# A change to a kernel

A Trainium2 kernel in Tile. Each change is traced through the code before it is run; then its result is given, and at the end why.

## The inputs

From the reference program:

~~~python
D_MODEL = 1024
BATCH = 1
SEQ = 1024
DEPTH = 2
N_MIXERS = 2
HG_HEADS = 8
HG_DK = D_MODEL // HG_HEADS
HG_DV = D_MODEL // HG_HEADS
HG_KDIM = HG_HEADS * HG_DK
HG_VDIM = HG_HEADS * HG_DV
HG_CHUNK = 64
N_HGRN = (DEPTH + 1) // 2
LRU_WIDTH = D_MODEL
LRU_BLOCKS = 4
LRU_BW = LRU_WIDTH // LRU_BLOCKS
CONV_WIDTH = 4
LRU_C = 8.0
N_LRU = DEPTH // 2
D_FF = ((8 * D_MODEL // 3 + 255) // 256) * 256
EPS = 1e-6
kernel_name = "hgrn2_rglru_interleaved_trunk"
_drawn_inputs = setup_inputs
def setup_inputs(seed: int = 0) -> dict:
    key = jax.random.key(seed)
    ks = jax.random.split(key, 24)
    f32 = jnp.float32
    D = D_MODEL
    def nrm(k, shape, fan_in):
        return jax.random.normal(k, shape, f32) * (fan_in ** -0.5)
    x = jax.random.normal(ks[0], (BATCH, SEQ, D), f32)
    norm_mix = 1.0 + 0.02 * jax.random.normal(ks[1], (DEPTH, D), f32)
    norm_ffn = 1.0 + 0.02 * jax.random.normal(ks[2], (DEPTH, D), f32)
    norm_final = 1.0 + 0.02 * jax.random.normal(ks[3], (D,), f32)
    hgrn_w_in = nrm(ks[4], (N_HGRN, D, 2 * HG_KDIM + 2 * HG_VDIM), D)
    hgrn_lb = 0.1 * jax.random.normal(ks[5], (N_HGRN + 1, HG_KDIM), f32)
    hgrn_norm = 1.0 + 0.02 * jax.random.normal(ks[6], (N_HGRN, HG_DV), f32)
    hgrn_w_out = nrm(ks[7], (N_HGRN, HG_VDIM, D), HG_VDIM)
    lru_w_in = nrm(ks[8], (N_LRU, D, 2 * LRU_WIDTH), D)
    lru_conv_w = nrm(ks[9], (N_LRU, CONV_WIDTH, LRU_WIDTH), CONV_WIDTH)
    lru_conv_b = 0.01 * jax.random.normal(ks[10], (N_LRU, LRU_WIDTH), f32)
    lru_wa = nrm(ks[11], (N_LRU, LRU_BLOCKS, LRU_BW, LRU_BW), LRU_BW)
    lru_ba = 0.01 * jax.random.normal(ks[12], (N_LRU, LRU_WIDTH), f32)
    lru_wx = nrm(ks[13], (N_LRU, LRU_BLOCKS, LRU_BW, LRU_BW), LRU_BW)
    lru_bx = 0.01 * jax.random.normal(ks[14], (N_LRU, LRU_WIDTH), f32)
    a0 = jax.random.uniform(ks[15], (N_LRU, LRU_WIDTH), f32, 0.9, 0.999)
    s = a0 ** (1.0 / LRU_C)
    lru_lambda = jnp.log(s) - jnp.log1p(-s)
    lru_w_out = nrm(ks[16], (N_LRU, LRU_WIDTH, D), LRU_WIDTH)
    ffn_w_in = nrm(ks[17], (DEPTH, D, 2 * D_FF), D)
    ffn_w_out = nrm(ks[18], (DEPTH, D_FF, D), D_FF)
    return {"x": x, "norm_mix": norm_mix, "norm_ffn": norm_ffn, "norm_final": norm_final,
            "hgrn_w_in": hgrn_w_in, "hgrn_lb": hgrn_lb, "hgrn_norm": hgrn_norm, "hgrn_w_out": hgrn_w_out,
            "lru_w_in": lru_w_in, "lru_conv_w": lru_conv_w, "lru_conv_b": lru_conv_b,
            "lru_wa": lru_wa, "lru_ba": lru_ba, "lru_wx": lru_wx, "lru_bx": lru_bx,
            "lru_lambda": lru_lambda, "lru_w_out": lru_w_out,
            "ffn_w_in": ffn_w_in, "ffn_w_out": ffn_w_out}
def setup_inputs(seed=0):
    import zlib
    import numpy as np
    out = dict(_drawn_inputs(seed))
    spreads = {}
    factors = {'norm_ffn': 2.933,
     'norm_final': 27.164,
     'hgrn_lb': 6.736,
     'hgrn_norm': 4.136,
     'lru_ba': 200.0,
     'lru_bx': 64.0,
     'lru_conv_b': 8.0,
     'lru_wa': 3.044}
    for name, (base, spread) in spreads.items():
        noise = np.random.default_rng([zlib.crc32(name.encode()), seed]).standard_normal(out[name].shape)
        drawn = base * np.exp(spread * noise) if base else spread * noise
        out[name] = __import__('jax').numpy.asarray(drawn.astype(out[name].dtype))
    for name, factor in factors.items():
        out[name] = (out[name] * factor).astype(out[name].dtype)
    return out
~~~

## The kernel

This version passes the check below. Parts that the changes do not touch are left out, as marked.

~~~python
import math
from contextlib import ExitStack
import concourse.bass as bass
import concourse.tile as tile
from concourse import mybir
from concourse.masks import make_identity
from concourse._compat import with_exitstack
F32 = mybir.dt.float32
F32R = mybir.dt.float32r
I32 = mybir.dt.int32
U8 = mybir.dt.uint8
AF = mybir.ActivationFunctionType
ALU = mybir.AluOpType
P = 128
H = 512
EPS = 1e-6
GELU_C = 0.7978845608028654
N_ST, N_OUT = 7000.0, 1500.0
N_T = 1000.0
BLO = "010"
DELAY = {
    "n10": (12000.0, 8000.0),
    "n11": (34000.0, 4000.0),
    "n20": (7000.0, 3000.0),
    "n21": (7000.0, 3000.0),
    "n30": (12000.0, 8000.0),
    "n31": (34000.0, 4000.0),
}
TAILS = (1, 3)
GRP = 4
LASTO = ((0, 0), None, (1, 0), None, (0, 1), (1, 1))
G_PL = 5500.0
LATE = 1
LASTC = 2
N_F, N_G = 2000.0, 2000.0
XC = 8, 0
Q1, Q2, Q3, Q4 = 4000.0, 600.0, 9000.0, 4
W_AT = (4, 6)
AHEAD = 3
NBT = 1
BT = ("F", "slab")
WL = "01000"
G_LV, G_PK, G_PU, G_PO, LAG = 1300.0, 1000.0, 1500.0, 5500.0, 1000.0
@with_exitstack
def tile_trunk(
    ctx: ExitStack,
    tc: tile.TileContext,
    x: bass.AP,
    norm_mix: bass.AP,
# ... lines 50 to 67 left out
):
    nc = tc.nc
    _, S, D = x.shape
    KT = D // P
    NHALF = S // H
    CPH = H // P
    DFF = ffn_w_out.shape[1]
    NH = hgrn_w_in.shape[2] // (4 * P)
    NB = lru_wa.shape[1]
    cp = ctx.enter_context(tc.tile_pool(name="const", bufs=1))
    sp = ctx.enter_context(tc.tile_pool(name="work", bufs=2))
    ps = ctx.enter_context(tc.tile_pool(name="psum", bufs=8, space=bass.MemoryType.PSUM))
    dp = ctx.enter_context(tc.tile_pool(name="spill", bufs=1, space=bass.MemoryType.DRAM))
    keep = tc.keep_in_program_order
    fix = [True]
    def ordered(f):
        def g(*args, **kwargs):
            ins = f(*args, **kwargs)
            return keep(ins) if fix[0] else ins
        return g
    tt = ordered(nc.vector.tensor_tensor)
# ... lines 89 to 94 left out
    BUFS = {"slab": 57, "x": 16, "raw": 6, "whi": 6, "wlo": 6, "F": 1}
    def t2k(tag, name, dtype=F32):
        return sp.tile([P, H], dtype, tag=tag, name=name, bufs=BUFS.get(tag, 2))
    def slab(name, dtype=F32):
        return t2k("slab", name, dtype)
    def psb(name):
        return ps.tile([P, H], F32, tag="p", name=name, bufs=8)
    def pe(ins):
        return keep(ins)
    ident = cp.tile([P, P], F32, name="ident")
    make_identity(nc, ident[:])
    ones = cp.tile([P, P], F32, name="ones")
    nc.vector.memset(ones[:], 1.0)
    identi = cp.tile([P, P], U8, name="identi")
    nc.vector.tensor_copy(identi[:], ident[:])
    masks = {}
    def make_mask(m):
# ... lines 112 to 126 left out
        mi = cp.tile([P, P], U8, name=f"mask{m}")
# ... lines 128 to 130 left out
    xd = {(d, half): dp.tile([P, H], F32, name=f"xd{d}_{half}") for half in range(NHALF) for d in range(KT)}
    def half_of(d, half):
        if (d, half) not in xT:
            xT[d, half] = t2k("x", f"xT{d}_{half}")
        return xT[d, half][:]
    def put_away(d, half):
        nc.sync.dma_start(xd[d, half][:], half_of(d, half))
        del xT[d, half]
    def bring_back(ds, half):
        for d in ds:
            keep(nc.sync.dma_start(half_of(d, half), xd[d, half][:]))
    xr, sq0 = {}, {}
    def load_x(half, d):
        xr[half, d] = slab(f"xr{half}_{d}")
        dma(
            xr[half, d][:].rearrange("p (c f) -> p c f", f=P),
            x[0, half * H : (half + 1) * H, d * P : (d + 1) * P].rearrange("(c p) f -> p c f", p=P),
        )
    def turn_x(half, d):
        pt = psb(f"ptx{half}_{d}")
        for i in range(CPH):
            pe(nc.tensor.transpose(pt[:, i * P : (i + 1) * P], xr[half, d][:, i * P : (i + 1) * P], ident[:]))
        return pt
    def square_x(half, d):
        sq = t2k("A" if d else "u", f"sqx{half}_{d}")
        act(sq[:], xr[half, d][:], AF.Square)
        if d:
            keep(nc.gpsimd.tensor_tensor(sq0[half][:], sq0[half][:], sq[:], ALU.add))
        else:
            sq0[half] = sq
    def factors_x(half):
        st = sp.tile([P, CPH], F32, tag="st0", name=f"st0_{half}")
        sq = sq0[half][:].rearrange("p (c f) -> p c f", f=P)
        keep(nc.vector.tensor_reduce(st[:], sq, mybir.AxisListType.X, ALU.add))
        rs = cp.tile([P, CPH], F32, name=f"rsx{half}")
        vcopy(rs[:], rsqrt(f"n0{half}", st[:], 1.0 / D, CPH))
        return rs[:]
    def split(name, src, tag="slab", lo_engine=None, kept=False):
        hi = t2k({"slab": "slab", "w": "whi"}[tag], f"hi_{name}", F32R)
        lo = t2k({"slab": "slab", "w": "wlo"}[tag], f"lo_{name}", F32R)
        act(hi[:], src, AF.Copy)
        ins = (lo_engine.tensor_tensor if lo_engine else tt)(lo[:], src, hi[:], ALU.subtract)
        if kept:
            keep(ins)
        return hi, lo
    def halves(name, src, lo_engine=None):
        hi, lo = slab(f"hi_{name}", F32R), slab(f"lo_{name}", F32R)
        act(hi[:], src, AF.Copy)
        sub = (lo_engine or nc.vector).tensor_tensor
        return (hi, lo), lambda: keep(sub(lo[:], src, hi[:], ALU.subtract))
    def load(name, src, tag="raw"):
        raw = t2k(tag, f"raw_{name}")
        w = raw[:]
        if len(src.shape) == 3:
            w = w.rearrange("p (k f) -> p k f", k=src.shape[1])
        dma(w, src)
        return raw[:]
    def w_cols(name, w, c0, tag="w", lo_engine=None):
        src = w[:, c0 : c0 + P].rearrange("(k p) f -> p k f", p=P)
        raws = [load(f"{name}_{j}", src[:, 4 * j : 4 * j + 4, :]) for j in range(KT // 4)]
        res = []
        for j, raw in enumerate(raws):
            hi, lo = split(f"{name}_{j}", raw, tag, lo_engine)
            res += [(hi[:, k * P : (k + 1) * P], lo[:, k * P : (k + 1) * P]) for k in range(4)]
        return res
    def w_row(name, w, r, lo_engine=None, tag="w"):
        raws = [load(f"{name}_{j}", w[r : r + P, j * H : (j + 1) * H]) for j in range(D // H)]
        res = []
        for j, raw in enumerate(raws):
            hi, lo = split(f"{name}_{j}", raw, tag, lo_engine)
            res += [(hi[:, k * P : (k + 1) * P], lo[:, k * P : (k + 1) * P]) for k in range(4)]
        return res
    clock = [0.0]
    jobs, cores = [], []
    def step(c):
        try:
            c[1] = clock[0] + next(c[0])
        except StopIteration:
            (cores if c in cores else jobs).remove(c)
    def tick(ns):
        clock[0] += ns
        for c in jobs[:]:
            if c[1] <= clock[0]:
                step(c)
        for c in cores[:2]:
            if c[1] <= clock[0]:
                step(c)
    def start(gen):
        c = [gen, clock[0]]
        jobs.append(c)
        return c
    def finish(c):
        while c in jobs:
            step(c)
    def gemm(pt, ops, first=True, last=True, skip=False, ns=648):
        n = len(ops)
        for i, ((wh, wl), (xh, xl)) in enumerate(ops):
            st = (first and i == 0, last and i == n - 1)
            pe(mm(pt, wh, xh, start=st[0], stop=False, skip_group_check=skip))
            pe(mm(pt, wh, xl, start=False, stop=False, skip_group_check=skip))
            pe(mm(pt, wl, xh, start=False, stop=st[1], skip_group_check=skip))
            tick(ns)
    def rsqrt(name, src, scale, n):
        m = sp.tile([P, n], F32, tag="rs_m", name=f"rm_{name}")
        ts(m[:], src, scale, EPS, ALU.mult, ALU.add)
        yi = sp.tile([P, n], I32, tag="rs_i", name=f"ri_{name}")
        ts(yi[:], m[:].bitcast(I32), -0.5, 1597463007.0, ALU.mult, ALU.add)
        y = yi[:].bitcast(F32)
        for it in range(3):
            a = sp.tile([P, n], F32, tag="rs_a", name=f"ra_{name}_{it}")
            yn = sp.tile([P, n], F32, tag="rs_y", name=f"ry_{name}_{it}")
# ... lines 242 to 246 left out
    def norm_stats(name, half):
        acc = t2k("u", f"acc_{name}")
        act(acc[:], half_of(0, half), AF.Square)
        for d in range(1, KT):
            sq = t2k("A", f"sq_{name}_{d}")
            act(sq[:], half_of(d, half), AF.Square)
            tt(acc[:], acc[:], sq[:], ALU.add)
        yield DELAY[name][0]
        st = psb(f"st_{name}")
        for i in range(CPH):
            pe(mm(st[:, i : i + 1], acc[:, i * P : (i + 1) * P], ones[:, 0:1], start=True, stop=True))
        return rsqrt(name, st[:, :CPH], 1.0 / D, CPH)
    def row_scale(name, rs, n_bc):
        dg = sp.tile([P, CPH, P], F32, tag="slab", name=f"dg_{name}", bufs=BUFS["slab"])
# ... lines 261 to 272 left out
    def norm_half(name, wname, wi, half):
        nm = f"{name}{half}"
        rs = yield from norm_stats(nm, half)
        bc = yield from row_scale(nm, rs, DELAY[nm][1])
        hn[half] = []
        for d in range(KT):
            h = slab(f"hf_{nm}_{d}")
            stt(h[:], half_of(d, half), pc(wname, wi * KT + d), bc[:], ALU.mult, ALU.mult)
            hi, lo = split(f"hn_{nm}_{d}", h[:], lo_engine=nc.gpsimd if d % 2 else None)
            hn[half].append((hi[:], lo[:]))
            yield 0.0
    sops = {}
    rowf, rowjobs = {}, {}
    def row_factor(half):
        while half not in rowf:
            step(rowjobs[half])
        return rowf[half][:]
    def row_factors(nm, half):
        rs = yield from norm_stats(nm, half)
        bc = yield from row_scale(nm, rs, DELAY[nm][1])
        rowf[half] = t2k("B", f"bcs_{nm}")
        act(rowf[half][:], bc[:], AF.Copy)
    def norm_strassen(name, wname, wi, half):
        nm = f"{name}{half}"
        K2 = KT // 2
        def scaled(d):
            h = slab(f"hs_{nm}_{d}")
            act(h[:], half_of(d, half), AF.Copy, scale=pc(wname, wi * KT + d))
            return h
        def stats():
            rowjobs[half] = start(row_factors(nm, half))
            step(rowjobs[half])
            for d in range(KT):
                put_away(d, half)
        if half == 0:
            rowf.clear()
            sops["f"] = []
            for d in range(KT):
                h = scaled(d)
                sops["f"].append(h)
                key = "11" if d < K2 else "21"
                sops.setdefault(key, []).append(split(f"b_{nm}_{d}", h[:], lo_engine=nc.gpsimd))
            stats()
            return
            yield
        b11, b21 = sops["f"][:K2], sops["f"][K2:]
        b12, b22 = [], []
        pool = lambda *args: keep(nc.gpsimd.tensor_tensor(*args))
        def part(key, j, src, on_pool=False):
            r, low = halves(f"{key}_{nm}_{j}", src[:], nc.gpsimd if on_pool else None)
            def end():
                low()
                sops.setdefault(key, []).append(r)
            return end
        def step_t1(j):
            b12.append(scaled(j))
            pool(b11[j][:], b12[j][:], b11[j][:], ALU.subtract)
            return part("t1", j, b11[j])
        def step_22(j):
            b22.append(scaled(K2 + j))
            return part("22", j, b22[j])
        def step_t2(j):
            keep(tt(b11[j][:], b22[j][:], b11[j][:], ALU.subtract))
            pool(b12[j][:], b22[j][:], b12[j][:], ALU.subtract)
            return part("t2", j, b11[j])
        def step_t3(j):
            if j == 0:
                stats()
            return part("t3", j, b12[j])
        def step_t4(j):
            pool(b21[j][:], b11[j][:], b21[j][:], ALU.subtract)
            return part("t4", j, b21[j], True)
        low = None
        for f in (step_t1, step_22, step_t2, step_t3, step_t4):
            for j in range(K2):
                nxt = f(j)
                yield N_T
                if low:
                    low()
                low = nxt
        low()
    def hn_ops(ws, half):
        return list(zip(ws, hn[half]))
    def add_x(d, half, po):
        xs = half_of(d, half)
        tt(xs, xs, po[:], ALU.add)
    rates = []
    def lower_bounds():
        lbm, lb0, lb1, omlb = small("lbm"), small("lb0"), small("lb1"), small("omlb")
        tt(lbm[:], pcs("lb", 0, KT), pcs("lb", KT, KT), ALU.max)
        tt(lb0[:], pcs("lb", 0, KT), lbm[:], ALU.subtract)
        tt(lb1[:], pcs("lb", KT, KT), lbm[:], ALU.subtract)
        act(lb0[:], lb0[:], AF.Exp)
        act(lb1[:], lb1[:], AF.Exp)
        tt(lb0[:], lb0[:], lb1[:], ALU.add)
        nc.vector.reciprocal(lb0[:], lb0[:])
        tt(omlb[:], lb1[:], lb0[:], ALU.mult)
        return omlb
    def hgrn(norms, after):
        w_in, w_out = hgrn_w_in[0], hgrn_w_out[0]
        KD = NH * P
        operand, side, second, factors, raws = norms
        ws0, omlb = [], []
        ats = [sp.tile([P, CPH, P], F32, tag="slab", name=f"at{i}", bufs=BUFS["slab"]) for i in range(2)]
        n_at = [0]
        state = {}
        def core(h, half, hd, qt, ft, kt, vt, sink, flags):
# ... lines 380 to 469 left out
            ss = sp.tile([P, CPH], F32, tag="ss", name=f"ss_{nm}")
# ... lines 471 to 491 left out
        def drain(n=0):
            while len(cores) > n:
                step(cores[0])
        def drain_tail(n=0):
            for c in cores[: max(len(cores) - n, 0)]:
                while c in cores and not c[2]["tail"]:
                    step(c)
        def value_split(hp, j, raw, lo_engine=None):
            hi, lo = split(f"v{hp}_{j}", raw, "w", lo_engine, bool(lo_engine))
            return [(hi[:, k * 2 * P : (k + 1) * 2 * P], lo[:, k * 2 * P : (k + 1) * 2 * P]) for k in range(2)]
        def value_weights(hp):
            raws = [value_load(hp, j) for j in range(KT // 2)]
            return [w for j, raw in enumerate(raws) for w in value_split(hp, j, raw)]
        def values_out(hp, half, c2, pv):
            vt = slab(f"vt_{hp}_{half}_{c2}")
            for cc in range(2):
                q = slice(cc * 2 * P, (cc + 1) * 2 * P)
                c = 2 * c2 + cc
                act(vt[:, q], pv[:, q], AF.Copy, scale=factors.get(factors.rs, half)[:, c : c + 1])
            return vt
# ... lines 512 to 534 left out
        def values(hp, half, wv):
            vt = []
            for c2 in range(CPH // 2):
                pv = psb(f"pv_{hp}_{half}_{c2}")
                for cc in range(2):
                    t = slice((2 * c2 + cc) * P, (2 * c2 + cc + 1) * P)
                    ops = [((xh[:, t], xl[:, t]), w) for (xh, xl), w in zip(hn[half], wv)]
                    gemm(pv[:, cc * 2 * P : (cc + 1) * 2 * P], ops, ns=327)
                if c2 == 0 and hp:
                    drain_tail(1 - half)
                vt.append(values_out(hp, half, c2, pv))
            return vt
        def unit(h, half, hd, ws, vt, sink):
            wf, wq, wg = ws
            nm = f"{h}_{half}"
            def projected(n, w, o):
                pt = psb(f"p{n}_{nm}")
                gemm(pt[:], hn_ops(w, half))
                tt(o[:], pt[:], factors.get(factors.bc, half)[:], ALU.mult)
            def silu(o, name):
                sg = t2k("A", f"sg_{name}")
                act(sg[:], o[:], AF.Sigmoid)
                tt(o[:], o[:], sg[:], ALU.mult)
                return o
# ... lines 559 to 572 left out
            def gate():
                gt = slab(f"g_{nm}")
                projected("g", wg, gt)
                if not late:
                    drain(1)
                flags["g"] = silu(gt, f"g{nm}")
# ... lines 579 to 584 left out
        def out_w(hp, j, tag="w"):
            res = []
            for h in (2 * hp, 2 * hp + 1):
                hi, lo = split(f"ho{h}_{j}", load(f"ho{h}_{j}", w_out[h * P : (h + 1) * P, j * H : (j + 1) * H]), tag, nc.gpsimd)
                res.append((hi, lo))
            return res
        def out_half(hps, j, wss, hf):
            G = H // P
            pos = [psb(f"ho_{hps[0]}_{j * G + i}_{hf}") for i in range(G)] if len(hps) > 1 else [None] * G
            for n, (hp, ws) in enumerate(zip(hps, wss)):
                sk = sinks[2 * hp : 2 * hp + 2]
                first, end = n == 0, n == len(hps) - 1
                for i in range(G):
# ... lines 598 to 603 left out
                    if end:
                        add_x(j * G + i, hf, pos[i])
        def out_pair(hp, j, ws, halves=range(NHALF)):
            for hf in halves:
                out_half([hp], j, [ws], hf)
        sinks = []
        for h in range(NH):
# ... lines 611 to 615 left out
            if hd == 0:
                wv = value_weights(hp) if h else []
                if h == 0:
# ... lines 619 to 621 left out
                    for a in ats:
                        keep(nc.gpsimd.memset(a[:], 0.0))
                    factors.job = start(second())
                else:
                    vts = [values(hp, half, wv) for half in range(NHALF)]
            ws = ws0 if h == 0 else []
            for n, c0 in (("f", KD), ("q", 0), ("g", 3 * KD))[len(ws) :]:
                ws.append(w_cols(f"{n}{h}", w_in, c0 + h * P, "w" if h else "slab", nc.gpsimd if h else None))
            fix[0] = False
            gates = [unit(h, 0, hd, ws, vts[0], sink)]
            if h == 0:
                while len(hn[1]) < KT:
                    step(factors.job)
                vts.append(values(hp, 1, wv))
            gates.append(unit(h, 1, hd, ws, vts[1], sink))
            for g in gates:
                if g:
                    g()
            if hd == 0 and 0 < h < NH - 2:
                for j in range(D // H):
                    out_pair(hp - 1, j, out_w(hp - 1, j))
        last = [
            (hp, j, out_w(hp, j, tag)) for hp, tag in ((NH // 2 - 2, "w"), (NH // 2 - 1, "slab")) for j in range(D // H)
        ]
        for args in last:
            out_pair(*args, [0])
        n0 = start(after(0))
        for args in last:
            out_pair(*args, [1])
        drain()
        return [n0, start(after(1))]
    def decay_rates():
        sw, sden, ssq, sser = small("sw"), small("sden"), small("ssq"), small("sser")
        nhz, ncz = small("nhz"), small("ncz")
        lam = pcs("lam", 0, KT)
        keep(act(sw[:], lam, AF.Abs))
        act(sw[:], sw[:], AF.Exp, scale=-1.0)
        keep(ts(sden[:], sw[:], 2.0, None, ALU.add))
        nc.vector.reciprocal(sden[:], sden[:])
        tt(sw[:], sw[:], sden[:], ALU.mult)
# ... lines 662 to 672 left out
    def lru(norms, after):
        w_in, w_out = lru_w_in[0], lru_w_out[0]
        TB = lru_wa.shape[2] // P
        W = NB * TB * P
        tails, carry = {}, {}
        nhz, ncz = rates
        def conv_half(n, half, ws):
            res = []
            for i in range(TB):
# ... lines 682 to 692 left out
                if half + 1 < NHALF:
                    tails[c] = sp.tile([P, 3], F32, tag="tail", name=f"tail_{nm}")
# ... lines 695 to 697 left out
        def conv_w(n):
            return [w_cols(f"u{n * TB + i}", w_in, W + (n * TB + i) * P, "w", nc.gpsimd) for i in range(TB)]
        def gelu_w(c, tag="w"):
            return w_cols(f"y{c}", w_in, c * P, tag, nc.gpsimd)
        def gelu2(c, half, wy):
            nm = f"{c}_{half}"
            py = psb(f"py_{nm}")
            gemm(py[:], hn_ops(wy, half))
            y2 = slab(f"y2_{nm}")
            act(y2[:], py[:], AF.Square, scale=math.sqrt(0.044715))
            stt(y2[:], y2[:], 1.0, py[:], ALU.add, ALU.mult)
            act(y2[:], y2[:], AF.Tanh, scale=GELU_C)
            stt(y2[:], y2[:], 1.0, py[:], ALU.add, ALU.mult)
            return y2
        def recur(n, ucs, y2s, res, hold):
# ... lines 713 to 716 left out
            for half in range(NHALF):
# ... lines 718 to 744 left out
                for i in range(TB):
# ... lines 746 to 756 left out
                    if half + 1 < NHALF:
                        carry[c] = sp.tile([P, 1], F32, tag="carry", name=f"carry_{nm}")
# ... lines 759 to 763 left out
        def mixed(n, i, half, y2s, res, hold):
            y2 = y2s[i, half]
            stt(y2[:], hold[i, half][:], 0.5, y2[:], ALU.mult, ALU.mult)
            res[i, half] = split(f"my{n * TB + i}_{half}", y2[:])
        def project(n, my, ws, halves=range(NHALF)):
            for d in range(KT):
                for hf in halves:
                    po = psb(f"po_l{n}_{d}_{hf}")
                    ms = [my[i, hf] for i in range(len(ws))]
                    gemm(po[:], [(w[d], (m[0][:], m[1][:])) for w, m in zip(ws, ms)])
                    add_x(d, hf, po)
        def project_w(n, tag="w"):
            return [w_row(f"lo{n}_{i}", w_out, (n * TB + i) * P, nc.gpsimd, tag) for i in range(TB)]
        finish(norms[0])
        prev = None
        for n in range(NB):
# ... lines 780 to 817 left out
            for half in recur(n, ucs, y2s, my, hold):
                for i in range(1, TB):
                    if (i, half) in y2s:
                        continue
                    wys[i] = wys.get(i) or gelu_w(c0 + i)
                    y2s[i, half] = gelu2(c0 + i, half, wys[i])
                    mixed(n, i, half, y2s, my, hold)
            if n < NB - 1:
                prev = my
        ws = project_w(NB - 2)
        project(NB - 2, prev, ws, [0])
        project(NB - 1, my, wl, [0])
        n0 = start(after(0))
        for d0 in range(0, KT, GRP):
            pos = [psb(f"po_l_{d0 + i}_1") for i in range(GRP)]
            for part, m, w in ((0, prev, ws), (1, my, wl)):
                for i in range(GRP):
                    ops = [(wt[d0 + i], (m[k, 1][0][:], m[k, 1][1][:])) for k, wt in enumerate(w)]
                    gemm(pos[i][:], ops, part == 0, part == 1, True)
            for i in range(GRP):
                add_x(d0 + i, 1, pos[i])
        return [n0, start(after(1))]
    def ffn(l, norms, after):
        w_in, w_out = ffn_w_in[l], ffn_w_out[l]
        NF = DFF // P
        K2 = KT // 2
        add = nc.gpsimd.tensor_tensor
        spilled = lambda n: [dp.tile([P, H], F32, name=f"{n}d{l}_{j}") for j in range(NF // 2)]
        hd = {k: spilled(f"h{k}") for k in ("b11", "b21", "b22", "t1", "t2", "t3", "t4")}
        wd = {k: spilled(f"w{k}") for k in ("s1", "s2", "s3", "s4")}
        def products(pts, name, srcs, op, first=True, w_lo=None):
            ws = [split(f"{name}_{i}", src, "w", w_lo) for i, src in enumerate(srcs)]
            for k in range(K2):
                q = slice(k * P, (k + 1) * P)
                while len(sops.get(op, ())) <= k:
                    step(norms[1])
                for pt, (hi, lo) in zip(pts, ws):
                    xh, xl = sops[op][k]
                    gemm(pt[:], [((hi[:, q], lo[:, q]), (xh[:], xl[:]))], first and k == 0, True, True)
        def product(pt, name, src, op, first=True):
            products([pt], name, [src], op, first)
        def quarter(f, up, j, tag="raw"):
            src = w_in[j * D // 2 : (j + 1) * D // 2, up * DFF + f * P : up * DFF + (f + 1) * P]
            return load(f"fi{l}_{f}_{up}_{j}", src.rearrange("(k p) f -> p k f", p=P), tag)
        def begin(f, c11=None, saved=False, tag="raw"):
            nm = f"{l}_{f}"
            c11 = c11 or t2k("x", f"c11_{nm}")
            a11, a12 = quarter(f, 0, 0, tag), quarter(f, 0, 1, tag)
            pa, pb = psb(f"pa_{nm}"), psb(f"pb_{nm}")
            w_lo = nc.gpsimd if f < 3 and BLO[f] == "1" else None
            products([pa], f"a11_{nm}", [a11], "11", True, w_lo)
            products([pb], f"a12_{nm}", [a12], "21", True, w_lo)
            p1 = t2k("x", f"p1_{nm}") if saved else None
            first = p1 or c11
            act(first[:], pa[:], AF.Copy)
            tt(c11[:], first[:], pb[:], ALU.add)
            return a11, a12, p1 or pa, c11
        def gate(t, half):
            tt(t[:], t[:], row_factor(half), ALU.mult)
            act(t[:], t[:], AF.Silu)
        def sums(f, a11, a12, tag="raw"):
            a21, a22 = quarter(f, 1, 0), quarter(f, 1, 1, tag)
            s1, s2 = t2k("D", f"s1_{l}_{f}")[:], t2k("E", f"s2_{l}_{f}")[:]
            add(s1, a21, a22, ALU.add)
            add(s2, s1, a11, ALU.subtract)
            add(a12, a12, s2, ALU.subtract)
            add(a11, a11, a21, ALU.subtract)
            return s1, s2, a11, a12, a22
        hidden, later = {}, []
        def spill(where, t):
            nc.sync.dma_start(where[:], t)
        def store(f, half, t):
            key = f"b{f % 2 + 1}{2 - half}"
            hidden[f, half] = t
            if key != "b12":
                spill(hd[key][f // 2], t[:])
            if (f ^ 1, half ^ 1) in hidden and len([k for k in hidden if k[0] // 2 == f // 2]) == 4:
                later.append((x_sums, f // 2))
        def x_sums(j):
            b12, b11, b22, b21 = [hidden.pop((f, half))[:] for f in (2 * j, 2 * j + 1) for half in range(2)]
            add(b11, b12, b11, ALU.subtract)
            spill(hd["t1"][j], b11)
            add(b12, b22, b12, ALU.subtract)
            spill(hd["t3"][j], b12)
            add(b22, b22, b11, ALU.subtract)
            spill(hd["t2"][j], b22)
            add(b21, b21, b22, ALU.subtract)
            spill(hd["t4"][j], b21)
# ... lines 906 to 921 left out
        def sums_due():
            while later:
                f, j = later.pop(0)
                f(j)
        def rest(f, a11, a12, pa, c11, then=None, saved=False):
            nm = f"{l}_{f}"
            p1, pa = (pa, psb(f"pe_{nm}")) if saved else (None, pa)
            def evict(o):
                if p1:
                    tt(o[:], p1[:], pa[:], ALU.add)
                else:
                    act(o[:], pa[:], AF.Copy)
            s1, s2, s3, s4, a22 = sums(f, a11, a12)
            if then:
                then()
            pc_, pd = psb(f"pc_{nm}"), psb(f"pd_{nm}")
            product(pa, f"s2_{nm}", s2, "t2", saved)
            sums_due()
            if not saved:
                gate(c11, 0)
            u2 = t2k("x", f"u2_{nm}")
            evict(u2)
            product(pc_, f"s1_{nm}", s1, "t1")
            product(pa, f"s3_{nm}", s3, "t3", False)
            u3 = t2k("u", f"u3_{nm}")
            evict(u3)
            c22 = t2k("u", f"c22_{nm}")
            tt(c22[:], u3[:], pc_[:], ALU.add)
            product(pd, f"a22_{nm}", a22, "t4")
            tt(u3[:], u3[:], pd[:], ALU.subtract)
            tt(c11[:], c11[:], u3[:], ALU.mult)
            store(f, 0, c11)
            product(pc_, f"s4_{nm}", s4, "22", False)
            tt(u2[:], u2[:], pc_[:], ALU.add)
            gate(u2, 1)
            tt(u2[:], u2[:], c22[:], ALU.mult)
            store(f, 1, u2)
        def rest_pair(begun, ss):
            F2 = range(len(begun))
            banks = lambda n: [psb(f"{n}_{l}_{f}") for f in F2]
            col = lambda i: [t[i] for t in ss]
            pas = [b[2] for b in begun]
            p5, p3 = banks("p5"), banks("p3")
            products(p5, f"s1_{l}", col(0), "t1", True, WLO[0])
            products(p3, f"s4_{l}", col(3), "22", True, WLO[1])
            products(pas, f"s2_{l}", col(1), "t2", False, WLO[2])
            u2, u5, c12 = [], [], []
            for f in F2:
                for ts_, n in ((u2, "u2"), (u5, "u5"), (c12, "c12")):
                    ts_.append(t2k("x", f"{n}_{l}_{f}"))
                act(u2[f][:], pas[f][:], AF.Copy)
                tt(u5[f][:], u2[f][:], p5[f][:], ALU.add)
                tt(c12[f][:], u5[f][:], p3[f][:], ALU.add)
            p7 = banks("p7")
            products(p7, f"s3_{l}", col(2), "t3", True, WLO[3])
            for f in F2:
                tt(u2[f][:], u2[f][:], p7[f][:], ALU.add)
                tt(u5[f][:], u5[f][:], p7[f][:], ALU.add)
            p4 = banks("p4")
            products(p4, f"a22_{l}", col(4), "t4", True, WLO[4])
            for f in F2:
                tt(u2[f][:], u2[f][:], p4[f][:], ALU.subtract)
                c11 = begun[f][3]
                tt(c11[:], c11[:], u2[f][:], ALU.mult)
                store(f, 0, c11)
            def second_halves(_):
                for f in F2:
                    gate(c12[f], 1)
                    tt(c12[f][:], c12[f][:], u5[f][:], ALU.mult)
                    store(f, 1, c12[f])
            later.append((second_halves, None))
        NJ, DG, TAIL = NF // 2, KT // 2, TAILS[l]
        sub, plus = ALU.subtract, ALU.add
        def fetch(name, src, tag="slab"):
            t = t2k(tag, f"ld_{name}")
            keep(nc.sync.dma_start(t[:], src))
            return t[:]
        def w_part(name, f, cols, tag="raw"):
            return fetch(name, w_out[f * P : (f + 1) * P, cols * H : (cols + 1) * H], tag)
        def pair(name, wsrc, xsrc, w_lo, tag):
            w = split(f"w{name}", wsrc, tag, w_lo)
            return w, split(f"x{name}", xsrc)
        def mul(pt, ops, first=False, tiles=range(DG), c=slice(0, H)):
            (wh, wl), (xh, xl) = ops
            for i in tiles:
                q = slice(i * P, (i + 1) * P)
                gemm(pt[i][:, c], [((wh[:, q], wl[:, q]), (xh[:, c], xl[:, c]))], first, True, True, c_ns(c))
        def c_ns(c):
            return 648.0 * (c.stop - c.start) / H
        def loads(r, j):
            nm = f"{l}_{r}_{j}"
            top, bot = 2 * j, 2 * j + 1
            if r == 0:
                tags = ("x", "x") if j < 2 else ("raw", "raw") if j < 3 else ("raw", "slab")
                a11, b11 = w_part(f"a11{nm}", top, 0, tags[0]), fetch(f"b11{nm}", hd["b11"][j][:], tags[1])
                return a11, b11, w_part(f"a12{nm}", bot, 0, tags[0]), fetch(f"b21{nm}", hd["b21"][j][:], tags[1])
            if r == 3:
                return w_part(f"a22{nm}", bot, 1), fetch(f"t4{nm}", hd["t4"][j][:])
            keys = (("s2", "t2"), ("s1", "t1")) if r == 1 else (("s3", "t3"), ("s4", "b22"))
            return [fetch(f"{k}{nm}", d[k][j][:], t) for ks in keys for k, d, t in zip(ks, (wd, hd), ("raw", "slab"))]
        def items(n, r, j, ld):
            nm = f"{l}_{r}_{j}"
            tag = "w" if r == 0 and j < 2 else "slab"
            first = pair(f"1{nm}", ld[0], ld[1], None if n < 4 else nc.gpsimd, tag)
            return first, pair(f"2{nm}", ld[2], ld[3], None, tag) if len(ld) > 2 else None
        def close(name, d, half, pt, c=slice(0, H)):
            y = t2k("D" if d % 2 else "E", f"y{name}{l}_{d}_{half}_{c.start}")
            tt(y[:, c], pt[:, c], row_factor(half)[:, c], ALU.mult)
            xs = half_of(d, half)[:, c]
            tt(xs, xs, y[:, c], ALU.add)
        def close_a(r):
            for i in range(DG):
                d, half = [(i, 1), (i, 0), (DG + i, 0), (DG + i, 1)][r]
                close("a", d, half, pa[i])
        def close_b(r):
            for i in range(DG):
                d, half = [(i, 1), (DG + i, 0), (i, 0)][r]
                close("b", d, half, pb[i])
        seq = [(r, j) for r in range(4) for j in range(NJ)]
        lds, its = {}, {}
        backs = {(0, 6): [(0, 1)], (1, 6): [(0, 0), (DG, 0)], (3, 4): [(DG, 1)]}
        def ahead(n, n_ld):
            if n in lds and n not in its:
                its[n] = items(n, *seq[n], lds[n])
            for m in range(n + 1, min(n + n_ld + 1, len(seq))):
                if m not in lds:
                    for d, half in backs.get(seq[m], ()):
                        bring_back(range(d, d + DG), half)
                    lds[m] = loads(*seq[m])
        WLO = [nc.gpsimd if c == "1" else None for c in WL]
        finish(norms[0])
        ex = [t2k(BT[i], f"c11_{l}_{2 + i}") for i in range(NBT)]
        begun, ss = [], []
        for f in range(2):
            begun.append(begin(f))
            ss.append(sums(f, *begun[f][:2], "x" if f else "raw"))
        begun += [begin(2 + i, ex[i], True, "x") for i in range(NBT)]
        for b in begun:
            gate(b[3], 0)
        rest_pair(begun[:2], ss)
        finish(norms[1])
        for f in range(2, 2 + NBT):
            rest(f, quarter(f, 0, 0), quarter(f, 0, 1), *begun[f][2:], saved=True)
        made = []
        for f in range(2 + NBT, NF - 1):
            if f % 2 or f in (4, 8):
                later.append((w_sums, len(made)))
                made.append(f)
            rest(f, *begin(f))
        b0 = begin(NF - 1)
        for n in range(2):
            lds[n] = loads(*seq[n])
        rest(NF - 1, *b0, lambda: lds.update({2: loads(*seq[2])}))
        for n in range(2):
            its[n] = items(n, *seq[n], lds[n])
        sops.clear()
        pa, pb = [[psb(f"p{n}_{l}_{i}") for i in range(DG)] for n in "ab"]
        res = []
        late = None
        for n, (r, j) in enumerate(seq):
            ahead(n + 2, 3)
            if n == 5:
                sums_due()
            for m in (3, 4, 5) if r == 3 else ():
                ahead(n + m, 1)
            ia, ib = its[n]
            if n < len(seq) - TAIL:
                mul(pa, ia, n == 0)
            elif n == len(seq) - 1:
                NC = CPH // LASTC if l else CPH
                if l:
                    final_squares(1, range(DG), 0, CPH)
                for c0 in range(0, CPH, NC):
                    c = slice(c0 * P, (c0 + NC) * P)
                    for i in range(DG):
                        for m in range(TAIL):
                            mul(pa, its[n - TAIL + 1 + m][0], tiles=[i], c=c)
                        if l:
                            close("a", DG + i, 1, pa[i], c)
                    if l:
                        res.append(start(after(1, c0, NC, DG)))
# ... lines 1103 to 1114 left out
    def final_squares(half, ds, c0, n):
# ... lines 1116 to 1130 left out
        for d in ds:
            xs = half_of(d, half)[:, q]
            act(xs, xs, AF.Copy, scale=pc("fin", d))
    def final(half, c0=0, n=CPH, first=0):
        nm = f"fin{half}_{c0}"
        final_squares(half, range(first, KT), c0, n)
# ... lines 1137 to 1180 left out
    mix = cp.tile([P, 2 * KT], F32, name="mix")
    nrows = sum(v.shape[0] for _, v in vecs)
    prm = cp.tile([P, nrows], F32, name="prm")
    col = {"mix": 0}
    def load_rows():
        r0 = 0
        for name, v in vecs:
            dma(rows[r0 : r0 + v.shape[0], :], v)
            col[name] = r0
            r0 += v.shape[0]
    def turn_rows(o, src, n):
        pt = psb("prm_ps")
        pe(nc.tensor.transpose(pt[:, :n], src[:n, :], ident[:n, :n]))
        vcopy(o[:, :n], pt[:, :n])
    def pc(name, i):
        t = mix if name == "mix" else prm
        return t[:, col[name] + i : col[name] + i + 1]
    def pcs(name, i, n):
        return prm[:, col[name] + i : col[name] + i + n]
    def small(name, n=KT):
        return cp.tile([P, n], F32, name=name)
    def value_load(hp, j):
        src = hgrn_w_in[0][:, 2 * NH * P + hp * 2 * P : 2 * NH * P + (hp + 1) * 2 * P]
        return load(f"v{hp}_{j}", src.rearrange("(k p) f -> p k f", p=P)[:, 2 * j : 2 * j + 2, :])
# ... lines 1205 to 1207 left out
        def get(which, half):
            while half not in which:
                step(factors.job)
            return which[half]
    hn.update({0: [], 1: []})
    def operand(half, d):
        pt = turn_x(half, d)
        hi, lo = slab(f"hi_x{half}_{d}", F32R), slab(f"lo_x{half}_{d}", F32R)
        act(hi[:], pt[:], AF.Copy, scale=pc("mix", d))
        stt(lo[:], pt[:], pc("mix", d), hi[:], ALU.mult, ALU.subtract)
        if d % 8 < XC[half]:
            vcopy(half_of(d, half), pt[:])
        else:
            act(half_of(d, half), pt[:], AF.Copy)
        hn[half].append((hi[:], lo[:]))
    def scales(half, n_bc):
        factors.rs[half] = factors_x(half)
        bc = yield from row_scale(f"n0{half}", factors.rs[half], n_bc)
        factors.bc[half] = slab(f"bc0_{half}")
        act(factors.bc[half][:], bc[:], AF.Copy)
    first_scales = scales(0, 0.0)
    def side(k):
        if k < 4:
            square_x(0, 2 * k)
            square_x(0, 2 * k + 1)
        else:
            square_x(1, 2 * k - 8)
            square_x(1, 2 * k - 7)
        if k == 5:
            next(first_scales)
    def second():
        yield Q1
        next(first_scales, None)
        turn_rows(prm, rows, nrows)
        for d in range(KT):
            operand(1, d)
            yield Q2
            if d == Q4:
                last = scales(1, 0.0)
                next(last)
        yield Q3
        next(last, None)
# ... lines 1250 to 1264 left out
_INS = [
# ... lines 1266 to 1269 left out
_OUTS = [((1, 1024, 1024), "float32")]
def kernel(**inputs):
# ... lines 1272 to 1277 left out
    arrays, args = {}, []
    for name in _INS:
        a = _np.ascontiguousarray(inputs[name])
        arrays[f"in_{name}_dram"] = a
        args.append(nc.dram_tensor(f"in_{name}_dram", a.shape, _mybir.dt.from_np(a.dtype), kind="ExternalInput").ap())
    for i, (shape, dtype) in enumerate(_OUTS):
        dt = _mybir.dt.from_np(_np.dtype(dtype))
        args.append(nc.dram_tensor(f"out_{i}_dram", shape, dt, kind="ExternalOutput").ap())
# ... lines 1286 to 1290 left out
~~~

## The check

Each version is built for the chip and then run in the instruction-level simulator with its race detector on. The run must end, and the outputs must be finite and agree with the reference within bounds. A version can fail by a data race, a semaphore race, a deadlock, NaN or inf, wrong values, a read of memory that it has not written, or a refusal by the build. The simulator fills memory that was never written with NaN and refuses most reads of bytes that still belong to an earlier tile. Tile gives a tile its slot at its first write; tiles of one tag take their slots in the order in which the code first writes them, while other ready work may be reordered; a deadlock over slots is found when the kernel is built. The race detector takes semaphore waits and drains, with what follows from them, as order. Queue order serves between TensorE's matmuls and transposes, except in the row-tile case below; on another engine it does not order a compute instruction's write after an earlier compute instruction's read, whatever the distance. It also counts as data races, when nothing orders them, two engines on one PSUM bank and 32-partition quadrant, reads included; two matmuls from different row tiles of one tiling mode into one bank and quadrant; and two Pool instructions in which different Q7 cores both read or both write the same 16 partitions, the cores being counted from each operand's start partition. A wait on an engine's compute instruction covers its earlier compute instructions. Most reads of SBUF or PSUM bytes last written under another tensor's name are refused, padding included.

## Change 1, to the kernel above

~~~diff
--- before.py
+++ after.py
@@ -17,14 +17,13 @@
 GELU_C = 0.7978845608028654
 N_ST, N_OUT = 7000.0, 1500.0
 N_T = 1000.0
-BLO = "010"
 DELAY = {
     "n10": (12000.0, 8000.0),
-    "n11": (34000.0, 4000.0),
+    "n11": (25500.0, 6000.0),
     "n20": (7000.0, 3000.0),
     "n21": (7000.0, 3000.0),
     "n30": (12000.0, 8000.0),
-    "n31": (34000.0, 4000.0),
+    "n31": (25500.0, 6000.0),
 }
 TAILS = (1, 3)
 GRP = 4
@@ -39,7 +38,6 @@
 AHEAD = 3
 NBT = 1
 BT = ("F", "slab")
-WL = "01000"
 G_LV, G_PK, G_PU, G_PO, LAG = 1300.0, 1000.0, 1500.0, 5500.0, 1000.0
 @with_exitstack
 def tile_trunk(
@@ -311,37 +309,36 @@
                 h = scaled(d)
                 sops["f"].append(h)
                 key = "11" if d < K2 else "21"
-                sops.setdefault(key, []).append(split(f"b_{nm}_{d}", h[:], lo_engine=nc.gpsimd))
+                sops.setdefault(key, []).append(split(f"b_{nm}_{d}", h[:]))
             stats()
             return
             yield
         b11, b21 = sops["f"][:K2], sops["f"][K2:]
         b12, b22 = [], []
-        pool = lambda *args: keep(nc.gpsimd.tensor_tensor(*args))
-        def part(key, j, src, on_pool=False):
-            r, low = halves(f"{key}_{nm}_{j}", src[:], nc.gpsimd if on_pool else None)
+        def part(key, j, src):
+            r, low = halves(f"{key}_{nm}_{j}", src[:])
             def end():
                 low()
                 sops.setdefault(key, []).append(r)
             return end
         def step_t1(j):
             b12.append(scaled(j))
-            pool(b11[j][:], b12[j][:], b11[j][:], ALU.subtract)
+            keep(tt(b11[j][:], b12[j][:], b11[j][:], ALU.subtract))
             return part("t1", j, b11[j])
         def step_22(j):
             b22.append(scaled(K2 + j))
             return part("22", j, b22[j])
         def step_t2(j):
             keep(tt(b11[j][:], b22[j][:], b11[j][:], ALU.subtract))
-            pool(b12[j][:], b22[j][:], b12[j][:], ALU.subtract)
             return part("t2", j, b11[j])
         def step_t3(j):
             if j == 0:
                 stats()
+            keep(tt(b12[j][:], b22[j][:], b12[j][:], ALU.subtract))
             return part("t3", j, b12[j])
         def step_t4(j):
-            pool(b21[j][:], b11[j][:], b21[j][:], ALU.subtract)
-            return part("t4", j, b21[j], True)
+            keep(tt(b21[j][:], b11[j][:], b21[j][:], ALU.subtract))
+            return part("t4", j, b21[j])
         low = None
         for f in (step_t1, step_22, step_t2, step_t3, step_t4):
             for j in range(K2):
@@ -637,6 +634,8 @@
             for g in gates:
                 if g:
                     g()
+            if 3 <= h < 6:
+                weights_ahead(0, h - 3, "raw", nc.gpsimd)
             if hd == 0 and 0 < h < NH - 2:
                 for j in range(D // H):
                     out_pair(hp - 1, j, out_w(hp - 1, j))
@@ -837,6 +836,31 @@
             for i in range(GRP):
                 add_x(d0 + i, 1, pos[i])
         return [n0, start(after(1))]
+    ready = {}
+    def weights_ahead(l, f, tag, lo_engine):
+        w_in = ffn_w_in[l]
+        add = nc.gpsimd.tensor_tensor
+        def quarter(up, j):
+            src = w_in[j * D // 2 : (j + 1) * D // 2, up * DFF + f * P : up * DFF + (f + 1) * P]
+            return load(f"wa{l}_{f}_{up}_{j}", src.rearrange("(k p) f -> p k f", p=P), tag)
+        def put(op, src):
+            parts = split(f"wa{op}_{l}_{f}", src, "w", lo_engine)
+            ready[l, f, op] = [dp.tile([P, H], F32R, name=f"{n}{op}_{l}_{f}") for n in ("wh", "wl")]
+            for where, t in zip(ready[l, f, op], parts):
+                nc.sync.dma_start(where[:], t[:])
+        a11, a12 = quarter(0, 0), quarter(0, 1)
+        put("a11", a11)
+        put("a12", a12)
+        if f > 1:
+            return
+        a21, a22 = quarter(1, 0), quarter(1, 1)
+        s3 = t2k(tag, f"was3_{l}_{f}")[:]
+        add(s3, a11, a21, ALU.subtract)
+        add(a21, a21, a22, ALU.add)
+        add(a11, a21, a11, ALU.subtract)
+        add(a12, a12, a11, ALU.subtract)
+        for op, src in (("s1", a21), ("s4", a12), ("s2", a11), ("s3", s3), ("a22", a22)):
+            put(op, src)
     def ffn(l, norms, after):
         w_in, w_out = ffn_w_in[l], ffn_w_out[l]
         NF = DFF // P
@@ -845,8 +869,8 @@
         spilled = lambda n: [dp.tile([P, H], F32, name=f"{n}d{l}_{j}") for j in range(NF // 2)]
         hd = {k: spilled(f"h{k}") for k in ("b11", "b21", "b22", "t1", "t2", "t3", "t4")}
         wd = {k: spilled(f"w{k}") for k in ("s1", "s2", "s3", "s4")}
-        def products(pts, name, srcs, op, first=True, w_lo=None):
-            ws = [split(f"{name}_{i}", src, "w", w_lo) for i, src in enumerate(srcs)]
+        def products(pts, name, srcs, op, first=True):
+            ws = [src if type(src) is tuple else split(f"{name}_{i}", src, "w") for i, src in enumerate(srcs)]
             for k in range(K2):
                 q = slice(k * P, (k + 1) * P)
                 while len(sops.get(op, ())) <= k:
@@ -856,17 +880,21 @@
                     gemm(pt[:], [((hi[:, q], lo[:, q]), (xh[:], xl[:]))], first and k == 0, True, True)
         def product(pt, name, src, op, first=True):
             products([pt], name, [src], op, first)
-        def quarter(f, up, j, tag="raw"):
+        def quarter(f, up, j):
             src = w_in[j * D // 2 : (j + 1) * D // 2, up * DFF + f * P : up * DFF + (f + 1) * P]
-            return load(f"fi{l}_{f}_{up}_{j}", src.rearrange("(k p) f -> p k f", p=P), tag)
-        def begin(f, c11=None, saved=False, tag="raw"):
+            return load(f"fi{l}_{f}_{up}_{j}", src.rearrange("(k p) f -> p k f", p=P))
+        def made_ready(f, op):
+            parts = [t2k(tag, f"{tag}{op}_{l}_{f}", F32R) for tag in ("whi", "wlo")]
+            for t, where in zip(parts, ready[l, f, op]):
+                nc.sync.dma_start(t[:], where[:])
+            return tuple(parts)
+        def begin(f, ws=None, c11=None, saved=False):
             nm = f"{l}_{f}"
             c11 = c11 or t2k("x", f"c11_{nm}")
-            a11, a12 = quarter(f, 0, 0, tag), quarter(f, 0, 1, tag)
+            a11, a12 = ws or (quarter(f, 0, 0), quarter(f, 0, 1))
             pa, pb = psb(f"pa_{nm}"), psb(f"pb_{nm}")
-            w_lo = nc.gpsimd if f < 3 and BLO[f] == "1" else None
-            products([pa], f"a11_{nm}", [a11], "11", True, w_lo)
-            products([pb], f"a12_{nm}", [a12], "21", True, w_lo)
+            product(pa, f"a11_{nm}", a11, "11")
+            product(pb, f"a12_{nm}", a12, "21")
             p1 = t2k("x", f"p1_{nm}") if saved else None
             first = p1 or c11
             act(first[:], pa[:], AF.Copy)
@@ -875,8 +903,8 @@
         def gate(t, half):
             tt(t[:], t[:], row_factor(half), ALU.mult)
             act(t[:], t[:], AF.Silu)
-        def sums(f, a11, a12, tag="raw"):
-            a21, a22 = quarter(f, 1, 0), quarter(f, 1, 1, tag)
+        def sums(f, a11, a12):
+            a21, a22 = quarter(f, 1, 0), quarter(f, 1, 1)
             s1, s2 = t2k("D", f"s1_{l}_{f}")[:], t2k("E", f"s2_{l}_{f}")[:]
             add(s1, a21, a22, ALU.add)
             add(s2, s1, a11, ALU.subtract)
@@ -956,15 +984,15 @@
             gate(u2, 1)
             tt(u2[:], u2[:], c22[:], ALU.mult)
             store(f, 1, u2)
-        def rest_pair(begun, ss):
+        def rest_pair(begun, ws):
             F2 = range(len(begun))
             banks = lambda n: [psb(f"{n}_{l}_{f}") for f in F2]
-            col = lambda i: [t[i] for t in ss]
+            col = lambda op: [ws[f, op] for f in F2]
             pas = [b[2] for b in begun]
             p5, p3 = banks("p5"), banks("p3")
-            products(p5, f"s1_{l}", col(0), "t1", True, WLO[0])
-            products(p3, f"s4_{l}", col(3), "22", True, WLO[1])
-            products(pas, f"s2_{l}", col(1), "t2", False, WLO[2])
+            products(p5, "s1", col("s1"), "t1", True)
+            products(p3, "s4", col("s4"), "22", True)
+            products(pas, "s2", col("s2"), "t2", False)
             u2, u5, c12 = [], [], []
             for f in F2:
                 for ts_, n in ((u2, "u2"), (u5, "u5"), (c12, "c12")):
@@ -973,12 +1001,12 @@
                 tt(u5[f][:], u2[f][:], p5[f][:], ALU.add)
                 tt(c12[f][:], u5[f][:], p3[f][:], ALU.add)
             p7 = banks("p7")
-            products(p7, f"s3_{l}", col(2), "t3", True, WLO[3])
+            products(p7, "s3", col("s3"), "t3", True)
             for f in F2:
                 tt(u2[f][:], u2[f][:], p7[f][:], ALU.add)
                 tt(u5[f][:], u5[f][:], p7[f][:], ALU.add)
             p4 = banks("p4")
-            products(p4, f"a22_{l}", col(4), "t4", True, WLO[4])
+            products(p4, "a22", col("a22"), "t4", True)
             for f in F2:
                 tt(u2[f][:], u2[f][:], p4[f][:], ALU.subtract)
                 c11 = begun[f][3]
@@ -1048,17 +1076,16 @@
                     for d, half in backs.get(seq[m], ()):
                         bring_back(range(d, d + DG), half)
                     lds[m] = loads(*seq[m])
-        WLO = [nc.gpsimd if c == "1" else None for c in WL]
         finish(norms[0])
         ex = [t2k(BT[i], f"c11_{l}_{2 + i}") for i in range(NBT)]
-        begun, ss = [], []
-        for f in range(2):
-            begun.append(begin(f))
-            ss.append(sums(f, *begun[f][:2], "x" if f else "raw"))
-        begun += [begin(2 + i, ex[i], True, "x") for i in range(NBT)]
+        ws = {(f, op): made_ready(f, op) for f in range(2 + NBT) for op in ("a11", "a12")}
+        ws.update({(f, op): made_ready(f, op) for op in ("s1", "s4", "s2", "s3", "a22") for f in range(2)})
+        of = lambda f: (ws[f, "a11"], ws[f, "a12"])
+        begun = [begin(f, of(f)) for f in range(2)]
+        begun += [begin(2 + i, of(2 + i), ex[i], True) for i in range(NBT)]
         for b in begun:
             gate(b[3], 0)
-        rest_pair(begun[:2], ss)
+        rest_pair(begun[:2], ws)
         finish(norms[1])
         for f in range(2, 2 + NBT):
             rest(f, quarter(f, 0, 0), quarter(f, 0, 1), *begun[f][2:], saved=True)
@@ -1082,6 +1109,8 @@
             ahead(n + 2, 3)
             if n == 5:
                 sums_due()
+            if l == 0 and r == 1 and j % 3 == 1 and j < 9:
+                weights_ahead(1, j // 3, "x", None)
             for m in (3, 4, 5) if r == 3 else ():
                 ahead(n + m, 1)
             ia, ib = its[n]
~~~

### Trace

1. The hunks, in diff order.
 - Constants: `BLO` and `WL` go; `DELAY` changes for "n11" and "n31".
 - `norm_strassen`: the lo subtractions of half 0 and of t4, and the t1, t3 and t4 differences move from Pool to Vector. The t3 difference moves from `step_t2` into `step_t3`. Tag "slab".
 - `hgrn`: `weights_ahead(0, h - 3, "raw", nc.gpsimd)` for h = 3, 4, 5. Tags "raw", "whi", "wlo", plus new DRAM tiles.
 - New `ready` and `weights_ahead`: four quarter loads, one `s3` tile, Pool differences, splits, stores to DRAM.
 - `products`, `quarter`, `begin`, `sums`, `rest_pair`: the Pool options and load tags go. Ready-made hi/lo tuples are accepted, and `made_ready` loads them into "whi"/"wlo".
 - `ffn` opening: 16 `made_ready` pairs replace the in-line splits.
 - `ffn` second part: for l = 0, r = 1, j = 1, 4, 7, `weights_ahead(1, j // 3, "x", None)`, with loads in tag "x".

2. `norm_strassen` order. `step_t3` now runs `keep(tt(b12[j][:], b22[j][:], b12[j][:], ALU.subtract))`. Its inputs are b12 from `step_t1` and b22 from `step_22`; neither is overwritten by `step_t2`, which writes only b11. T3 is still b22 - b12. `step_t4` reads b11 after T2 was formed there, as before. All are F32 SBUF operands on Vector, legal. Values hold.

3. Values in `weights_ahead`. `sums` made s1 = a21+a22, s2 = s1-a11, s4 = a12-s2, s3 = a11-a21. The new code makes s3 = a11-a21 first, then a21 = a21+a22 (s1), a11 = a21-a11 (s2), a12 = a12-a11 (s4). These are the same four. The `put("a11", ...)` and `put("a12", ...)` reads come before the overwrites in code, so Tile keeps those write-after-read orders. For f = 2 only a11 and a12 are stored; `made_ready` for f = 2 asks only for those. Every key is written before it is read.

4. The hgrn calls, tag "raw" with 6 slots. f = 0 takes a11, a12, a21, a22, s3: five tiles. Could s3 lack a slot? The sixth slot, and slots of earlier raw tiles whose splits come earlier in code, serve it. Five is at most 6, so this closes. Each `put` takes one "whi" and one "wlo" tile, released when its DMA to DRAM ends.

5. The 16 `made_ready` pairs in 6 slots of "whi". Order: a11/a12 for f = 0, 1, 2 (indices 0 to 5), then s1 (6, 7), s4 (8, 9), s2 (10, 11), s3 (12, 13), a22 (14, 15). Index 6 waits for index 0, read by `begin(0)`; index 15 waits for index 9, s4 of f = 1. Consumption follows the same order, and the products that free index 9 need only "t1" and "22", made on slabs. The half-1 `put_away` DMAs later on the sync queue are needed only for further "x" slots, after s2. No cycle appears here.

6. The last hunk, tag "x": `BUFS` gives 16 slots. Numbers: D_FF = 2816, NF = 22, NJ = 11, so `seq[n]` for r = 1, j = 1 is n = 12. Which "x" tiles are live there?

7. Both halves were put away before the second part (`put_away(d, half)` inside `stats`), or, if any was not, its tile is still in place. `backs` brings tiles home: (0, 6) gives d 0..3 of half 1, four tiles; (1, 6) gives d 0..3 and d 4..7 of half 0, eight tiles. At n = 12 the code runs `ahead(n + 2, 3)`, that is `ahead(14, 3)`, with m in `range(15, 18)`. `seq[17]` is (11 + 6) = (1, 6). At n = 11, m stopped at 16. So the eight tiles are brought back at n = 12, in the lines before `weights_ahead`.

8. Count at that point: 4 + 8 = 12 residual tiles. These are not temporaries: `close` adds into `half_of(d, half)` in place, and they hold x for the next layer. Only `put_away` deletes an `xT` entry, and that next occurs in the norm for layer 1's ffn.

9. `weights_ahead(1, 0, "x", None)` then loads a11, a12 (slots 13, 14), a21, a22 (slots 15, 16), and calls `s3 = t2k(tag, ...)`, first written by `add(s3, a11, a21, ALU.subtract)`. That is the 17th live "x" tile. Even if every hidden-layer tile was freed by `sums_due` at n = 5, all 16 slots are taken.

10. Can one of the four loads be released before s3 is written? a11: `add(a11, a21, a11, ...)` comes after the s3 line and must wait for its read. a21: `add(a21, a21, a22, ...)` overwrites what s3 reads, so it waits for s3. a22: read by that same add, so it stays. a12: `add(a12, a12, a11, ...)` needs the new a11, hence s3. All four releases depend on s3.

11. Can a residual tile be released first? Its last uses lie in the lru and the norm after it. The lru's `w_cols` splits with tag "w" take "whi"/"wlo" slots and must be first written after the "s1", "s4", "s2", "s3" tiles of `put`, whose sources wait on s3. The later `bring_back` at (3, 4), for d 4..7 of half 1, also needs "x" slots, after s3 in tag order. The release of any of the 12 thus follows s3.

12. Could reordering help? Bring-back writes precede the loads in code, and tiles of one tag are first written in code order, so s3 remains seventeenth on every schedule. The calls at j = 4 and 7 come later; f = 1 would need five again beside the 12.

13. Other places, briefly. The DRAM tiles are F32R and reloaded into F32R tiles, so the DMA does no cast and is legal on the sync queue. Pool touches only SBUF in `weights_ahead`. Parts of `w_sums` and the closing lines are left out, but none printed can free an `xT` tile between steps 7 and 9.

14. Forecast: the slot cycle over tag "x" is met while the kernel is built, on every schedule: s3 waits for a slot, and every holder of one waits, directly or through the next layer, on s3. The arithmetic, the DRAM hand-off and the 16 pairs at the opening look sound, so no other fault comes ahead of the deadlock.

Verdict before the run: it deadlocks (chance of passing: 4 in 100).

### Result

The version was refused by the build.

~~~text
ValueError: only gpsimd can initiate dmas that cast (dtypes that differ, or float32r to float32r), but attempted to cast in_=AP(tensor=Tile(name='hi_waa11_0_0_2881', shape=VecI64([128, 512]), dtype=dt.float32r, base_partition=0, manual_sbuf_range=None, manual_base_name=None, donated_from=None), offset=0, ap=[[512, 128], [1, 512]], const_val=None, runtime_checks=(), dep_tracking_offset=None) to out=AP(tensor=Tile(name='wha11_0_0_2885', shape=VecI64([128, 512]), dtype=dt.float32r, base_partition=0, manual_sbuf_range=None, manual_base_name=None, donated_from=None), offset=0, ap=[[512, 128], [1, 512]], const_val=None, runtime_checks=(), dep_tracking_offset=None)
  line 1291, in tile_trunk: norms = ph(norms, ah)
  line 638, in hgrn: weights_ahead(0, h - 3, "raw", nc.gpsimd)
  line 852, in weights_ahead: put("a11", a11)
  line 850, in put: nc.sync.dma_start(where[:], t[:])
~~~

## Trying a fix

The build refuses a DMA that casts and is not issued from gpsimd, and it counts float32r to float32r as a cast. The message names `hi_waa11_0_0_2881`, the hi part that `split` makes in `put("a11", a11)`, and `wha11_0_0_2885`, the DRAM tile that change 1 allocates as F32R. `nc.sync.dma_start(where[:], t[:])` joins them. Step 13 took equal dtypes for no cast and was wrong. `made_ready` has the same slip on the way back. A repair must move both directions to gpsimd; this keeps the F32R destination that the matmuls read. A second fault waits behind it, the one of steps 6 to 12: at n = 12, 12 residual tiles and 5 temporaries exceed the 16 "x" slots. The two five-tile calls therefore belong before n = 12, where `seq[17]` triggers eight bring-backs.

~~~diff
--- before.py
+++ after.py
@@ -848,5 +848,5 @@
             ready[l, f, op] = [dp.tile([P, H], F32R, name=f"{n}{op}_{l}_{f}") for n in ("wh", "wl")]
             for where, t in zip(ready[l, f, op], parts):
-                nc.sync.dma_start(where[:], t[:])
+                nc.gpsimd.dma_start(where[:], t[:])
         a11, a12 = quarter(0, 0), quarter(0, 1)
         put("a11", a11)
@@ -887,5 +887,5 @@
             parts = [t2k(tag, f"{tag}{op}_{l}_{f}", F32R) for tag in ("whi", "wlo")]
             for t, where in zip(parts, ready[l, f, op]):
-                nc.sync.dma_start(t[:], where[:])
+                nc.gpsimd.dma_start(t[:], where[:])
             return tuple(parts)
         def begin(f, ws=None, c11=None, saved=False):
@@ -1110,6 +1110,6 @@
             if n == 5:
                 sums_due()
-            if l == 0 and r == 1 and j % 3 == 1 and j < 9:
-                weights_ahead(1, j // 3, "x", None)
+            if l == 0 and n in (6, 9, 12):
+                weights_ahead(1, n // 3 - 2, "x", None)
             for m in (3, 4, 5) if r == 3 else ():
                 ahead(n + m, 1)
~~~

Both DMA directions now come from the engine that may cast, and a second rounding leaves rounded values alone. In tag "x", n = 6 holds 4 residual tiles and 5 temporaries; n = 9 holds at most 14 even if the earlier five linger; n = 12 holds 12 and 2. The calls follow `sums_due` at n = 5, so the hidden tiles can go. The remaining risks are the Pool queue, which now mixes these DMAs with its arithmetic, and left-out lines. Chance of passing: 77 in 100.

The patched version passed the check.

The run confirms that the two moves to gpsimd cure the refusal; the patched version was not run on a chip. "A repair must move both directions to gpsimd" is too strong: the rule also admits plain float32 copies on the sync queue. The transfers to and from DRAM now share gpsimd with Pool's arithmetic. The third hunk moves the layer 1 calls to n = 6, 9 and 12; no run tested it alone, so the slot deadlock stays unproven.

## Why change 1 failed

The Trainium skill's DMA page, "DMA: Bandwidth & Descriptors", gives the deciding rule: a float32r source is read as float32, so a float32r destination always casts, and casting belongs to DMAs issued from GpSimd. What protected these lines before the change is that float32r stayed out of the printed DMAs: `load`, `spill` and `fetch` move `F32` tiles, and `split` made the float32r parts on chip.

On a chip. The build refuses this version, so no program exists and nothing reaches a chip.

The trace in hindsight. Step 13 went wrong: "The DRAM tiles are F32R and reloaded into F32R tiles, so the DMA does no cast and is legal on the sync queue." The printed `dp.tile([P, H], F32R, ...)` beside `nc.sync.dma_start` showed the case. Step 14 repeated the error by calling the DRAM hand-off sound, and its claim that no other fault comes ahead of the deadlock is false: the sync-queue DMA in the `hgrn` call at h = 3 was refused first.

The slot count of steps 6 to 12 recounts: 4 + 8 residual tiles plus five makes 17 against 16 slots of "x" at n = 12. No run reached that count, since the build stopped in `hgrn`, which is traced earlier. The patched version avoids it. At n = 6 and at n = 9 the call's five tiles stand beside the four residual tiles of `(0, 6)`, 9 of 16 slots. The eight tiles for `(1, 6)`, index 17, come back in `ahead(14, 3)` at n = 12, where the call for f = 2 takes only two, which makes 14.

To carry over. When a change starts moving float32r tiles by DMA, check the destination dtype and the issuing engine of each `dma_start`, since a float32r destination counts as a cast even from a float32r source and only GpSimd may issue it.
